# A change to a kernel

A Trainium2 kernel in raw Bass. Each change is traced through the code before it is run; then its result is given, and at the end why.

## The inputs

From the reference program:

~~~python
D_MODEL = 1024
BATCH = 1
SEQ = 512
DEPTH = 1
HEAD_DIM = 64
D_MIX = D_MODEL
D_ATTN = D_MIX // 2
D_SGU = D_MIX - D_ATTN
N_ATTN_HEADS = D_ATTN // HEAD_DIM
N_SGU_GROUPS = D_SGU // HEAD_DIM
SGU_GROUP_DIM = D_SGU // N_SGU_GROUPS
D_IN_PROJ = 3 * D_ATTN + 2 * D_SGU
DILATED_BRANCHES = ((128, 1), (512, 4), (2048, 16))
SGU_CHUNK = 128
D_FF = 4 * D_MODEL
N_REL_BUCKETS = 32
REL_MAX_DISTANCE = 1024
RMS_EPS = 1e-6
LN_EPS = 1e-5
NEG_INF = -1e30
DEPTH_2 = 2
CHUNK = 64
EPS = 1e-6
D_CONV = D_MODEL // 2
N_CONV_GROUPS = 4
CONV_WIDTH = 31
D_POOL = D_MODEL // 2
POOL_WINDOWS = (2, 4, 8, 16)
N_POOL_GROUPS = len(POOL_WINDOWS)
POOL_GROUP = D_POOL // N_POOL_GROUPS
HG_HEADS = 8
HG_DK = D_MODEL // HG_HEADS
HG_DV = HG_DK
D_HG = HG_HEADS * HG_DK
D_FF_2 = -(-8 * D_MODEL // (3 * 256)) * 256
N_EVEN = (DEPTH_2 + 1) // 2
N_ODD = DEPTH_2 // 2
_drawn_inputs = setup_inputs
def setup_inputs(seed=0):
    out = dict(first_inputs(seed))
    for name, value in second_inputs(seed + 1).items():
        if name != "x":
            out[name + "_2"] = value
    return out
def setup_inputs(seed=0):
    import zlib
    import numpy as np
    out = dict(_drawn_inputs(seed))
    spreads = {}
    factors = {'sgu_ln_b': 4.551,
     'cp_dw_b_2': 8.0,
     'cp_ln_g_2': 3.489,
     'cp_ln_b_2': 8.0,
     'cp_pool_scale_2': 2.801,
     'hg_gn_g_2': 3.664}
    for name, (base, spread) in spreads.items():
        noise = np.random.default_rng([zlib.crc32(name.encode()), seed]).standard_normal(out[name].shape)
        drawn = base * np.exp(spread * noise) if base else spread * noise
        out[name] = __import__('jax').numpy.asarray(drawn.astype(out[name].dtype))
    for name, factor in factors.items():
        out[name] = (out[name] * factor).astype(out[name].dtype)
    return out
~~~

## The kernel

This version passes the check below. Parts that the changes do not touch are left out, as marked.

~~~python
import math
from contextlib import ExitStack
import numpy as np
import concourse.bass as bass
from concourse import mybir
ALU = mybir.AluOpType
ACT = mybir.ActivationFunctionType
F32 = mybir.dt.float32
F32R = mybir.dt.float32r
I32 = mybir.dt.int32
P = 128
SEQ = 512
D = 1024
KT = D // P
# ... lines 15 to 66 left out
for _name, _n in VECTORS:
    COL[_name] = sum(n for _, n in VECTORS[:len(COL)])
N_VEC = sum(n for _, n in VECTORS)
# ... lines 70 to 91 left out
    def before(self, name, tag, turn=0):
# ... lines 93 to 132 left out
def build(nc, x, w, vec, sgu_w, sgu_b, rel_bias, dw_w, pool_w, ident_c, onehot_c, lnmult_c,
          poolinv_c, mask_c, diag_c, shifted_c, fold_c, scratch, phased, out):
    banks = bank_plan()
    nth, before = banks.nth, banks.before
    with ExitStack() as ctx:
# ... lines 138 to 141 left out
        ident = sb("ident", [P, P])
# ... lines 143 to 150 left out
        h_hi = sb("h_hi", [P, KT, SEQ], F32R)
        h_lo = sb("h_lo", [P, KT, SEQ], F32R)
# ... lines 153 to 170 left out
        m_hi = sb("m_hi", [P, KT, SEQ], F32R)
        m_lo = sb("m_lo", [P, KT, SEQ], F32R)
# ... lines 173 to 263 left out
        ps = ctx.enter_context(nc.psum_tensor("ps", [P, 8, 512], F32))
# ... lines 265 to 292 left out
        hi_ready = sem("hi_ready")
        lo_ready = sem("lo_ready")
# ... lines 295 to 414 left out
        def _(sp):
            for t in range(TT):
                sp.dma_start(xin[:, t, :], x[t * P:(t + 1) * P, :]).then_inc(x_in[t], 16)
                if t == 0:
                    sp.dma_start(ident[:, :], ident_c).then_inc(gains_in, 16)
# ... lines 420 to 537 left out
        def _(pool):
# ... lines 539 to 593 left out
            for j in range(4):
                pool.wait_ge(pout_hi, j + 1)
                pool.tensor_tensor(m_lo[:, 4 + j, :], pout[:, j, :], m_hi[:, 4 + j, :].bitcast(F32), ALU.subtract)\
# ... lines 597 to 614 left out
        def _(act):
# ... lines 616 to 648 left out
            def h_parts(n, i, ready, name, off=0, units={}):
                for k in range(KT):
# ... lines 651 to 654 left out
                    act.activation(h_hi[:, k, :], xT[:, k, :], ACT.Copy, scale=vecs[:, c:c + 1]).then_inc(hi_ready, 1)
                    square(i, k, xT[:, k, :])
            def h_parts_late_squares(n, i, name, first):
                squares = {0: (0,), 1: (1,), 4: (2,), 5: (3,), 6: (4, 5), 7: (6, 7)}
                for k in range(KT):
# ... lines 660 to 662 left out
                    if k == 0:
                        act.wait_ge(x_half, n)
                        act.activation(h_hi[:, 0, first_cols], xT[:, 0, first_cols], ACT.Copy, scale=vecs[:, c:c + 1])
                    cols = slice(0, SEQ) if k else second_cols
                    act.wait_ge(x_ready, KT * (n - 1) + k + 1)
                    act.activation(h_hi[:, k, cols], xT[:, k, cols], ACT.Copy, scale=vecs[:, c:c + 1]).then_inc(hi_ready, 1)
# ... lines 669 to 692 left out
            def first_hi(k):
                act.wait_ge(h32_ready, k + 1)
                act.activation(h_hi[:, k, :], bank("start", ("tmp", k % 2)), ACT.Copy).then_inc(hi_ready, 1)
# ... lines 696 to 750 left out
            def pair_high(p):
                act.wait_ge(filled[7], nth("att", "o", p))
                act.activation(tile_of(m_hi, p), bank("att", "o"), ACT.Copy).then_inc(o_hi, 1)
            def attend(p, u_count, units, before_it, following=None):
# ... lines 755 to 783 left out
                act.activation(tile_of(m_hi, 4 + p), ug[:, :], ACT.Copy).then_inc(sg_hi, 1)
# ... lines 785 to 834 left out
            def ffn_up(j0, g, turn_of_bank, par, turn=0, per=0, begin=0, middle=None):
# ... lines 836 to 840 left out
                for m in range(4):
                    act.wait_ge(drained[banks.bank(stage, ("m", m))], nth(stage, ("m", m), turn_of_bank))
                    act.activation(m_hi[:, 4 * par + m, :], relu[:, m % 2, :], ACT.Square).then_inc(hid_hi, 1)
# ... lines 844 to 914 left out
            def pool_out(j):
# ... lines 916 to 921 left out
                act.activation(m_hi[:, 4 + j, :], pout[:, j, :], ACT.Copy).then_inc(pout_hi, 1)
# ... lines 923 to 943 left out
            for j in range(4):
# ... lines 945 to 949 left out
                act.activation(m_hi[:, j, :], csq[:, j, :], ACT.Copy).then_inc(cs_hi, 1)
# ... lines 951 to 954 left out
            def glu(layer):
                first, stage = U_GLU[layer], f"glu{layer}"
                done = 2 * GLU_GROUPS * layer
                def up(j0, g, par, turn, per, middle=None, begin=0):
# ... lines 959 to 965 left out
                    for i in range(2):
                        act.wait_ge(ghid_ready, g * 2 + (done + i + 1))
                        act.activation(m_hi[:, 2 * par + i, :], ghid[:, i, :], ACT.Copy).then_inc(ghid_hi, 1)
# ... lines 969 to 1007 left out
            def head_out(n):
                act.wait_ge(ho_ready, n + 1)
                act.activation(tile_of(m_hi, n), ho[:, :], ACT.Copy).then_inc(ho_hi, 1)
# ... lines 1011 to 1067 left out
            h_parts(5, 7, out_done_is("hgout"), "norm_ffn_g_2", KT, {5: (U_GLU[1], 0)})
            glu(1)
            for k in range(KT):
                glu_x(1)(k)
                square(8, k, xT[:, k, :])
                c = COL["final_g_2"] + k
                act.activation(yT[:, k, :], xT[:, k, :], ACT.Copy, scale=vecs[:, c:c + 1]).then_inc(y_ready, 1)
            act.wait_ge(filled[3], nth("end", "sum"))
            act.activation(yrs[:, :], bank("end", "sum")[:, 0:TT], ACT.Ln, bias=eps6[:, :], scale=1.0 / D)\
                .then_inc(drained[3], 1)
            act.wait_ge(drained[3], nth("end", "sum"))
            act.activation(yrs[:, :], yrs[:, :], ACT.Exp, scale=-0.5).then_inc(yrs_ready, 1)
            act.wait_ge(yrs_ready, 1)
            for t, h in OUT_ORDER[0::2]:
                b = banks.bank("end", ("y", t, h))
                act.wait_ge(filled[b], nth("end", ("y", t, h)))
                act.activation(otok[:, t, h * D // 2:(h + 1) * D // 2], ps[:, b, :], ACT.Copy, scale=yrs[:, t:t + 1])\
                    .then_inc(drained[b], 1)
        @block.tensor
        def _(pe):
            def unit(first, j, xh, xl, kts, stage, tags, starts, stops, turn=0, per=0, order=(0, 1, 2, 3), use=None,
                     wait_tile=None, by_tile=None, part=slice(0, 8), begun=None):
                use = turn if use is None else use
                by_tile = stops if by_tile is None else by_tile
                u = first + j
                s = u % RING
                pe.wait_ge(unit_lo, turn * per + (u + 1))
                begun = part.start > 0 if begun is None else begun
                tiles = [(a, m) for m in order for a in range(2)] if by_tile else [(a, m) for a in range(2) for m in order]
                for a, m in tiles[part]:
                    if wait_tile and m == order[0]:
                        wait_tile(a)
                    b = banks.bank(stage, tags[m])
                    if starts and a == 0:
                        pe.wait_ge(drained[b], before(stage, tags[m], use))
                    for i, (wt, xt) in enumerate(((wlo, xh), (whi, xl), (whi, xh))):
                        last = stops and a == 1 and i == 2
                        mm = pe.matmul(ps[:, b, :], wt[:, s, a, m * P:(m + 1) * P], xt[:, kts[a], :],
                                       start=starts and a == 0 and i == 0, stop=last)
                        if not begun:
                            mm.then_inc(unit_begun, 1)
                            begun = True
                        if last:
                            mm.then_inc(filled[b], 1)
            def unit_high_first(first, j, kts, stage, tags, n, order):
                u = first + j
                s = u % RING
                pe.wait_ge(unit_lo, u + 1)
                for a in range(2):
                    pe.wait_ge(hi_ready, KT * n + kts[a] + 1)
                    for m in order:
                        b = banks.bank(stage, tags[m])
                        if j == 0 and a == 0:
                            pe.wait_ge(drained[b], before(stage, tags[m]))
                        for i, wt in enumerate((wlo, whi)):
                            mm = pe.matmul(ps[:, b, :], wt[:, s, a, m * P:(m + 1) * P], h_hi[:, kts[a], :],
                                           start=j == 0 and a == 0 and i == 0, stop=False)
                            if m == order[0] and a == 0 and i == 0:
                                mm.then_inc(unit_begun, 1)
                    pe.wait_ge(lo_ready, KT * (n - 1) + kts[a] + 1)
                    for m in order:
                        b = banks.bank(stage, tags[m])
                        last = j == 3 and a == 1
                        mm = pe.matmul(ps[:, b, :], whi[:, s, a, m * P:(m + 1) * P], h_lo[:, kts[a], :],
                                       start=False, stop=last)
                        if last:
                            mm.then_inc(filled[b], 1)
            def group(first, j0, stage, tags, turn=0, per=0, order=(0, 1, 2, 3), use=None, n=None, between=None,
                      halfway=None, half=3):
                for j in range(4):
                    def tile(a, j=j):
                        k = 2 * j + a
                        if n == 0:
                            pe.wait_ge(h32_lo, k + 1)
                        else:
                            pe.wait_ge(lo_ready, KT * (n - 1) + k + 1)
                    for part in (slice(0, 4), slice(4, 8)) if j == half and halfway else (slice(0, 8),):
                        unit(first, j0 + j, h_hi, h_lo, (2 * j, 2 * j + 1), stage, tags, j == 0, j == 3, turn, per, order,
                             use, tile if n is not None else None, j == 3 and n is None, part)
                        if halfway and part.stop == 4:
# ... lines 1148 to 1156 stand in the diff
                if i == 1:
                    pe.wait_ge(sq_used, KT * i - 1)
                    pe.matmul(ps[:, b, :], ones[:, :], ss[:, :], start=True, stop=False)
                    pe.wait_ge(sq_ready, KT * i)
                    pe.matmul(ps[:, b, :], ones[:, :], sq[:, 1, :], start=False, stop=True).then_inc(filled[b], 1)
                elif i == 3:
                    pe.wait_ge(sq_used, KT * i - 2)
                    pe.matmul(ps[:, b, :], ones[:, :], ss[:, :], start=True, stop=False)
                    pe.wait_ge(sq_ready, KT * i - 1)
                    pe.matmul(ps[:, b, :], ones[:, :], sq[:, 0, :], start=False, stop=False)
                    pe.wait_ge(sq_ready, KT * i)
                    pe.matmul(ps[:, b, :], ones[:, :], sq[:, 1, :], start=False, stop=True).then_inc(filled[b], 1)
                elif i >= 5:
                    pe.wait_ge(round_ones_set, 1)
                    pe.wait_ge(ss_top_ready, i - 4)
                    pe.matmul(ps[:, b, :], round_ones[:, :], ss_parts[:, 0, :], start=True, stop=False)
                    pe.wait_ge(ss_rest_ready, i - 4)
                    pe.matmul(ps[:, b, :], round_ones[:, :], ss_parts[:, 1, :], start=False, stop=True).then_inc(filled[b], 1)
                else:
                    pe.wait_ge(sq_used, KT * i)
                    pe.matmul(ps[:, b, :], ones[:, :], ss[:, :], start=True, stop=True).then_inc(filled[b], 1)
            up_tags = [("m", m) for m in range(4)]
            pe.wait_ge(set_up, 1)
            for _ in range(8):
                pe.matmul(ps[:, 0, 0:P], ones[:, :], ones[:, :], start=True, stop=True)
            pe.wait_ge(gains_in, 16 * 2)
            pe.transpose(bank("start", "vec")[:, 0:N_VEC], vrows[:, :], ident[0:N_VEC, 0:N_VEC]).then_inc(filled[4], 1)
            def x_turned(t, tiles):
                for k in tiles:
                    if t == 0:
                        pe.wait_ge(drained[k], before("start", ("x", k)))
                    mm = pe.transpose(ps[:, k, t * P:(t + 1) * P], xin[:, t, k * P:(k + 1) * P], ident[:, :])
                    if t == TT - 1:
                        mm.then_inc(filled[k], 1)
            early = (4, 0, 5, 6, 1, 2, 3)
            pe.wait_ge(x_in[0], 16)
            x_turned(0, early)
            for t in range(1, TT):
                pe.wait_ge(x_in[t], 16)
                x_turned(t, early)
            pe.wait_ge(drained[4], before("start", "rs"))
            for t in range(TT):
                pe.wait_ge(xdiag_ready, t + 1)
                mm = pe.matmul(ps[:, 4, t * P:(t + 1) * P], ones[:, :], xdiag[:, t, :], start=True, stop=True)
            mm.then_inc(filled[4], 1)
            def unit_high_part_first(j):
                s = (U_ZV + j) % RING
                pe.wait_ge(unit_hi, U_ZV + j + 1)
                for a in range(2):
                    k = 2 * j + a
                    pe.wait_ge(hi_ready, k + 1)
                    for m in range(4):
                        if j == 0 and a == 0:
                            pe.wait_ge(drained[m], before("zv", ("m", m)))
                        mm = pe.matmul(ps[:, m, :], whi[:, s, a, m * P:(m + 1) * P], h_hi[:, k, :],
                                       start=j == 0 and a == 0, stop=False)
                        if a == 0 and m == 0:
                            mm.then_inc(unit_begun, 1)
                    pe.wait_ge(h32_lo, k + 1)
                    for m in range(4):
                        pe.matmul(ps[:, m, :], whi[:, s, a, m * P:(m + 1) * P], h_lo[:, k, :], start=False, stop=False)
                    pe.wait_ge(unit_lo, U_ZV + j + 1)
                    for m in range(4):
                        last = j == 3 and a == 1
                        mm = pe.matmul(ps[:, m, :], wlo[:, s, a, m * P:(m + 1) * P], h_hi[:, k, :], start=False, stop=last)
                        if last:
                            mm.then_inc(filled[m], 1)
            pe.wait_ge(rel_in, 16 * 3)
            for i in range(2):
                mm = pe.matmul(bank("start", "rel")[32 * i:32 * i + N_HEADS, :], relb[:, 0:N_HEADS], onehot[:, i * 512:(i + 1) * 512],
                               start=True, stop=True)
            mm.then_inc(filled[7], 1)
            unit_high_part_first(0)
            for t in range(TT):
                x_turned(t, (7,))
            for j in range(1, 4):
                unit_high_part_first(j)
            pe.wait_ge(small_in, 16 * 2)
            pe.wait_ge(drained[5], before("small", "taps"))
            pe.transpose(bank("small", "taps")[:, 0:4 * TAPS], trows[:, :], ident[0:4 * TAPS, 0:4 * TAPS])\
                .then_inc(filled[5], 1)
            for i in range(2):
                pe.wait_ge(drained[4 + i], before("small", f"ws{i}"))
                for g in range(4):
                    mm = pe.transpose(ps[:, 4 + i, g * P:(g + 1) * P], wsin[:, 4 * i + g, :], ident[:, :])
# ... lines 1242 to 1252 left out
            for j in range(4):
                pe.wait_ge(drained[4 + j], before("sgu", ("vt", j)))
                pe.wait_ge(sgu_y, j + 1)
                for t in range(TT):
                    mm = pe.transpose(ps[:, 4 + j, t * P:(t + 1) * P], gv[:, j, t * P:(t + 1) * P], ident[:, :])
# ... lines 1258 to 1275 left out
                    pe.wait_ge(k_zero, 2)
                    pe.wait_ge(qk_lo, p * 4 + (2 * e + 2))
                pe.wait_ge(drained[b], before("att", ("s", i), p))
                pe.matmul(ps[:, b, :], q_parts[:, e, cols], k_lo[:, e, :], start=True, stop=False)
                pe.matmul(ps[:, b, :], q_parts[:, e, cols], k_his[:, e, :], start=False, stop=True).then_inc(filled[b], 1)
            def values_turned(p):
                pe.wait_ge(drained[2], nth("qkv0", ("m", 2)) + p)
                pe.wait_ge(drained[6], before("att", "vtok", p))
                for t in range(TT):
                    mm = pe.transpose(ps[:, 6, t * P:(t + 1) * P], vT[:, t * P:(t + 1) * P], ident[:, :])
                mm.then_inc(filled[6], 1)
            def values(p):
                pe.wait_ge(drained[6], nth("att", ("t", 6), p))
                pe.wait_ge(drained[7], before("att", "o", p))
                for k in range(TT):
                    for e in range(2):
                        mm = pe.matmul(ps[own_rows(e), 7, :], vtok[:, k * P + HEAD_DIM * e:k * P + HEAD_DIM * (e + 1)],
                                       probT[:, e, k, :], start=k == 0, stop=k == TT - 1)
                mm.then_inc(filled[7], 1)
            def attend(p, piece, before_it, following=None,
                       cuts=(0, 2, 4, 6, 8, 10, 12, 14, 16, 18, 20, 22, 24, 28, 30, 32)):
                def dense(n):
                    lo, hi = cuts[n], cuts[n + 1]
                    for j in range(4):
                        part = slice(max(lo - 8 * j, 0), min(hi - 8 * j, 8))
                        if part.start < part.stop:
                            piece(j, part)
                def turn(i):
                    b, s = 6 + i % 2, banks.bank("att", ("s", i))
                    pe.wait_ge(drained[s], nth("att", ("s", i), p))
                    pe.wait_ge(drained[b], before("att", ("t", i), p))
                    for k in range(TT):
                        mm = pe.transpose(ps[:, b, k * P:(k + 1) * P], prob[:, i % 2, k * P:(k + 1) * P], ident[:, :])
                    mm.then_inc(filled[b], 1)
                if before_it is not None:
                    values(before_it)
                values_turned(p)
                dense(0)
                for i in range(6):
                    scores(i + 2, p)
                    dense(1 + 2 * i)
                    turn(i)
                    if i < 5:
                        dense(2 + 2 * i)
                dense(12)
                turn(6)
                dense(13)
                turn(7)
                if following is not None:
                    scores(0, following)
                dense(14)
                if following is not None:
                    scores(1, following)
            def head_units(j0, j, part, turn=0, per=0):
                unit(U_QKV + j0, j, h_hi, h_lo, (2 * j, 2 * j + 1), "qkv", up_tags, j == 0, j == 3, turn, per,
                     use=turn + (j0 // 4 - 1), part=part)
            order = ((4, 5), (0, 1), (6, 7), (2, 3))
            def out_unit(first, stage, j, part=slice(0, 8), wait_tile=None, by_tile=None):
                h = j // 4
                unit(first, j, m_hi, m_lo, order[j % 4], stage, [("h", h, m) for m in range(4)], j % 4 == 0, j % 4 == 3,
                     part=part, wait_tile=wait_tile, by_tile=by_tile)
            def wout_early(j, part):
                if j == 0:
                    pe.wait_ge(sg_lo, 2)
                if j == 1:
                    pe.wait_ge(drained[7], nth("att", "o", 1))
                if j == 2:
                    pe.wait_ge(sg_lo, 4)
                out_unit(U_WOUT, "wout", j, part)
            scores(0, 0)
            scores(1, 0)
            mixes()
            attend(0, lambda j, part: head_units(4, j, part), None, 1)
            with pe.Fori(0, PAIRS - 2) as r:
                attend(r + 1, lambda j, part: head_units(8, j, part, r, 4), r, r + 2)
            attend(PAIRS - 1, wout_early, PAIRS - 2, None, (0, 2, 4, 5, 7, 8, 10, 11, 13, 14, 15, 16, 17, 20, 21, 24))
            values(PAIRS - 1)
            out_unit(U_WOUT, "wout", 3, wait_tile=lambda a: pe.wait_ge(drained[7], nth("att", "o", PAIRS - 2 + a)),
                     by_tile=False)
            for j in range(4, 8):
# ... lines 1356 to 1362 stand in the diff
                for j in range(4):
                    h, i = j // 2, j % 2
                    def tile(a):
                        pe.wait_ge(hid_lo, g * 4 + (2 * i + a + 1))
                    kt = 4 * par + 2 * i
                    unit(U_FFN, j0 + j, m_hi, m_lo, (kt, kt + 1), "ffndown", [("d", h, m) for m in range(4)],
                         i == 0, i == 1, turn, per, use=g, wait_tile=tile)
            def norm_after(i, last):
                return lambda j: norm_sum(i) if j == last else None
            for j in range(4):
                unit_high_first(U_FFN, j, (2 * j, 2 * j + 1), "ffn0", up_tags, 1, (0, 1, 2, 3))
            norm_sum(2)
            with pe.Fori(0, FFN_GROUPS // 2 - 1) as i:
                ffn_up(4, i * 2, i, 16)
                ffn_down(8, i * 2, 0, i, 16)
                ffn_up(12, i * 2 + 1, i, 16)
                ffn_down(16, i * 2 + 1, 1, i, 16)
            ffn_up(8 * FFN_GROUPS - 12, FFN_GROUPS - 2)
            ffn_down(8 * FFN_GROUPS - 8, FFN_GROUPS - 2, 0)
# ... lines 1382 to 1388 stand in the diff
            group(U_CPIN, 4, "cpin", [("g", 2, m) for m in range(4)])
            group(U_CPIN, 8, "cpin", [("g", 1, m) for m in range(4)], order=(3, 1, 2, 0))
            def pool_product(j):
                b = banks.bank("cpin", ("pool", j))
                pe.wait_ge(drained[b], before("cpin", ("pool", j)))
                pe.wait_ge(pdiff_ready, j + 1)
                pe.matmul(ps[:, b, :], poolw[:, j, :], pdiff[:, j, :], start=True, stop=True).then_inc(filled[b], 1)
            def conv_phases(e):
                b = banks.bank("cpin", ("conv", e))
                pe.wait_ge(drained[b], before("cpin", ("conv", e)))
                pe.wait_ge(phase_in[e], 16)
                for g in range(PHASES):
                    for s in range(SHIFTS):
                        mm = pe.matmul(ps[:, b, g * P:(g + 1) * P], conv_tables[e][:, g * SHIFTS + s, :],
                                       blocks[:, e, g, LAG - s:LAG - s + P], start=s == 0, stop=s == SHIFTS - 1)
                mm.then_inc(filled[b], 1)
            def cpout(j, part=slice(0, 8), begun=None):
                h, kt = CPOUT_ORDER[j]
                def tile(a):
                    pe.wait_ge(cs_lo, kt + a + 1)
                unit(U_CPOUT, j, m_hi, m_lo, (kt, kt + 1), "cpout", [("h", h, m) for m in range(4)], kt == 4, kt == 2,
                     wait_tile=tile if j in (4, 5) else None, by_tile=kt == 2 or j in (2, 3), part=part, begun=begun)
            pe.wait_ge(set_up, 6)
            pe.wait_ge(table_ready, 2 * PHASES)
            conv_phases(0)
            pe.wait_ge(poolw_in, 16)
            for j in range(4):
                pool_product(j)
            conv_phases(1)
            pe.wait_ge(pout_lo, 2)
            cpout(0)
            pe.wait_ge(pout_lo, 4)
            cpout(1, slice(0, 4))
            b = banks.bank("cpin", "mean")
            pe.wait_ge(drained[b], before("cpin", "mean"))
            pe.wait_ge(csum_step, 3)
            pe.matmul(bank("cpin", "mean"), ones[:, :], csum[:, :], start=True, stop=True).then_inc(filled[b], 1)
            cpout(1, slice(4, 8))
            cpout(2, slice(0, 4))
            cpout(3, slice(0, 4), True)
            b = banks.bank("cpin", "var")
            pe.wait_ge(drained[b], before("cpin", "var"))
            pe.wait_ge(csum_step, 6)
            pe.matmul(bank("cpin", "var"), ones[:, :], csum[:, :], start=True, stop=True).then_inc(filled[b], 1)
            cpout(2, slice(4, 8))
            cpout(3, slice(4, 8), False)
            for j in range(4, 8):
                cpout(j)
            def glu(layer, n):
                first, stage = U_GLU[layer], f"glu{layer}"
                done = 2 * GLU_GROUPS * layer
                def up(j0, g, turn, per):
                    group(first, j0, stage, up_tags, turn, per, (0, 2, 1, 3), g)
                def down(j0, g, par, turn, per):
                    for h in range(2):
                        def tile(a):
                            pe.wait_ge(ghid_lo, g * 2 + (done + a + 1))
                        unit(first, j0 + h, m_hi, m_lo, (2 * par, 2 * par + 1), stage,
                             [("d", h, m) for m in range(4)], True, True, turn, per, use=g, wait_tile=tile)
                group(first, 0, stage, up_tags, 0, 0, (0, 2, 1, 3), 0, n, norm_after(5 + 2 * layer, 2))
                with pe.Fori(0, GLU_GROUPS // 2) as i:
                    up(4, i * 2 + 1, i, 12)
                    down(8, i * 2, 0, i, 12)
                    up(10, i * 2 + 2, i, 12)
                    down(14, i * 2 + 1, 1, i, 12)
                down(6 * GLU_GROUPS - 2, GLU_GROUPS - 1, 0, 0, 0)
            glu(0, 3)
            head_order = (1, 3, 0, 2)
            group(U_HGIN, 0, "hgin", up_tags, order=head_order, n=4, between=norm_after(6, 2))
            def head_sum(n, in_parts=True):
                pe.wait_ge(drained[4], before("hg", "sum", n))
                if in_parts:
                    pe.wait_ge(round_ones_set, 1)
                    pe.wait_ge(hsq_top_ready, n + 1)
                    pe.matmul(ps[:, 4, :], round_ones[:, :], hsq_top[:, :], start=True, stop=False)
                    pe.wait_ge(hsq_rest_ready, n + 1)
                    pe.matmul(ps[:, 4, :], round_ones[:, :], hsq_rest[:, :], start=False, stop=True).then_inc(filled[4], 1)
                else:
                    pe.wait_ge(hsq_ready, n + 1)
                    pe.matmul(ps[:, 4, :], ones[:, :], hsq[:, :], start=True, stop=True).then_inc(filled[4], 1)
            def core(n, dense, before_it, between=((4, 6), (6, 9), (9, 12), (12, 15), (15, 17), (17, 19), (19, 21), (21, 23),
# ... lines 1470 to 1477 left out
                for t in range(TT):
                    mm = pe.transpose(ps[:, 5, t * P:(t + 1) * P], iT[:, t * P:(t + 1) * P], ident[:, :])
# ... lines 1480 to 1498 left out
                for t in range(3):
                    mm = pe.transpose(ps[:, 5, t * P:(t + 1) * P], kk[:, t * P:(t + 1) * P], ident[:, :])
# ... lines 1501 to 1506 left out
                for w_ in range(2):
                    mm = pe.transpose(ps[:, 7, w_ * P:(w_ + 1) * P], score[:, w_, 0, :], ident[:, :])
# ... lines 1509 to 1531 left out
            def head_tiles(j0, turn=0, per=0, use=None):
                def piece(j, part):
                    unit(U_HGIN + j0, j, h_hi, h_lo, (2 * j, 2 * j + 1), "hgin", up_tags, j == 0, j == 3, turn, per,
# ... lines 1535 to 1539 left out
            def hgout(j, part=slice(0, 8), order=(0, 1, 2, 3)):
# ... lines 1541 to 1543 left out
                unit(U_HGOUT, j, m_hi, m_lo, (kt, kt + 1), "hgout", [("h", h, m) for m in range(4)], kt == 0, kt == 6,
# ... lines 1545 to 1552 left out
            def out_half(h, t):
                b = banks.bank("end", ("y", t, h))
                pe.wait_ge(drained[b], before("end", ("y", t, h)))
                for k in range(4):
                    pe.wait_ge(y_ready, 4 * h + k + 1)
                    mm = pe.transpose(ps[:, b, k * P:(k + 1) * P], yT[:, 4 * h + k, t * P:(t + 1) * P], ident[:, :])
# ... lines 1559 to 1572 left out
        def _(dve):
# ... lines 1574 to 1580 left out
            def lo_part(n, k, name, off=0):
                dve.wait_ge(hi_ready, KT * n + k + 1)
                dve.scalar_tensor_tensor(out=h_lo[:, k, :], in0=xT[:, k, :], scalar=col(name, off + k),
                                         in1=h_hi[:, k, :].bitcast(F32), op0=ALU.mult, op1=ALU.subtract)\
# ... lines 1585 to 1633 left out
            def token_scales(t):
                dve.wait_ge(xrs_ready, 2 * t + 2)
                dve.tensor_scalar(xdiag[:, t, :], ident[:, :], xrs[:, t:t + 1], None, ALU.mult).then_inc(xdiag_ready, 1)
# ... lines 1637 to 1669 left out
            def first_lo(k):
                dve.wait_ge(hi_ready, k + 1)
                dve.tensor_tensor(h_lo[:, k, :], bank("start", ("tmp", k % 2)), h_hi[:, k, :].bitcast(F32), ALU.subtract)\
# ... lines 1673 to 1755 left out
            def sgu_low(p):
                dve.wait_ge(sg_hi, p + 1)
                dve.tensor_tensor(tile_of(m_lo, 4 + p), ug[:, :], tile_of(m_hi, 4 + p).bitcast(F32), ALU.subtract)\
# ... lines 1759 to 1765 left out
            def pair_low(p):
                dve.wait_ge(o_hi, p + 1)
                dve.tensor_tensor(m_lo[:, p, :], ps[:, 7, :], m_hi[:, p, :].bitcast(F32), ALU.subtract)\
# ... lines 1769 to 1849 left out
            def ffn_up(g, turn_of_bank, par):
# ... lines 1851 to 1856 left out
                def parts(m):
# ... lines 1858 to 1862 left out
                    dve.tensor_tensor(m_lo[:, 4 * par + m, :], hid[:, m % 2, :], m_hi[:, 4 * par + m, :].bitcast(F32),
# ... lines 1864 to 1988 left out
            for j in range(4):
                dve.wait_ge(cs_hi, j + 1)
                dve.tensor_tensor(m_lo[:, j, :], csq[:, j, :], m_hi[:, j, :].bitcast(F32), ALU.subtract).then_inc(cs_lo, 1)
# ... lines 1992 to 1999 left out
            def glu(layer, finish):
# ... lines 2001 to 2003 left out
                def up(g, par):
# ... lines 2005 to 2015 left out
                    for i in range(2):
                        dve.wait_ge(ghid_ready, g * 2 + (done + i + 1))
                        dve.wait_ge(ghid_hi, g * 2 + (done + i + 1))
                        dve.tensor_tensor(m_lo[:, 2 * par + i, :], ghid[:, i, :], m_hi[:, 2 * par + i, :].bitcast(F32),
# ... lines 2020 to 2067 left out
            def head_low(n):
                dve.wait_ge(ho_hi, n + 1)
                dve.tensor_tensor(tile_of(m_lo, n), ho[:, :], tile_of(m_hi, n).bitcast(F32), ALU.subtract).then_inc(ho_lo, 1)
# ... lines 2071 to 2187 left out
def constants():
# ... lines 2189 to 2206 left out
    return {
        "ident": np.eye(P, dtype=np.float32),
# ... lines 2209 to 2217 left out
def kernel(**inputs):
# ... lines 2219 to 2231 left out
    vec = take("in_vectors", np.concatenate([get[name].reshape(-1, P) for name, _ in VECTORS]))
# ... lines 2233 to 2241 left out
    rest += [take("const_" + name, c[name]) for name in ("ident", "onehot", "lnmult", "poolinv", "mask", "diag")]
# ... lines 2243 to 2249 left out
~~~

## The check

Each version is built for the chip and then run in the instruction-level simulator with its race detector on. The run must end, and the outputs must be finite and agree with the reference within bounds. A version can fail by a data race, a semaphore race, a deadlock, NaN or inf, wrong values, a read of memory that it has not written, or a refusal by the build. The simulator fills memory that was never written with NaN and refuses most reads of bytes that still belong to an earlier tile.

## Change 1, to the kernel above

~~~diff
--- before.py
+++ after.py
@@ -1148,9 +1148,11 @@
                             halfway()
                     if between:
                         between(j)
-            def keep_clock(b, n):
-                for _ in range(n):
-                    pe.matmul(ps[:, b, 0:P], ident[:, :], ident[:, :], start=True, stop=True)
+            def keep_clock(b, runs):
+                for columns, n in runs:
+                    for i in range(n):
+                        pe.matmul(ps[:, b, 0:columns], h_hi[:, 4 + i % 4, 0:P], h_lo[:, i % 4, 0:columns],
+                                  start=True, stop=True)
             def norm_sum(i):
                 b = banks.bank(f"norm{i}", "sum")
                 pe.wait_ge(drained[b], before(f"norm{i}", "sum"))
@@ -1356,7 +1358,7 @@
                 out_unit(U_WOUT, "wout", j)
             norm_sum(1)
             pe.wait_ge(drained[3], nth("wout", ("h", 0, 3)))
-            keep_clock(3, 12)
+            keep_clock(3, ((SEQ // 2, 10), (P, 10)))
             def ffn_up(j0, turn_of_bank, turn=0, per=0):
                 group(U_FFN, j0, "ffnup", up_tags, turn, per, use=turn_of_bank)
             def ffn_down(j0, g, par, turn=0, per=0):
@@ -1382,7 +1384,7 @@
             ffn_down(8 * FFN_GROUPS - 4, FFN_GROUPS - 1, 1)
             norm_sum(3)
             pe.wait_ge(drained[1], nth("ffnup", ("m", 1), FFN_GROUPS - 2))
-            keep_clock(1, 12)
+            keep_clock(1, ((3 * SEQ // 4, 8), (SEQ // 2, 6)))
             for j in range(4):
                 unit_high_first(U_CPIN, j, (2 * j, 2 * j + 1), "cpin", [("g", 0, m) for m in range(4)], 2, (3, 1, 2, 0))
             norm_sum(4)
~~~

### Trace

1. The diff, hunk by hunk.
- Hunk 1: `keep_clock(b, runs)` replaces the `ident` by `ident` product. Stationary operand is `h_hi[:, 4 + i % 4, 0:P]`, moving operand `h_lo[:, i % 4, 0:columns]`, output `ps[:, b, 0:columns]`. No wait, no increment.
- Hunk 2: after `norm_sum(1)`, bank 3 gets 10 matmuls of 256 columns and 10 of 128.
- Hunk 3: after `norm_sum(3)`, bank 1 gets 8 of 384 and 6 of 256.

2. Are the operands legal? Both are F32R in SBUF on 128 partitions, the pair that `unit_high_first` mixes with F32R weights. Stationary width is 128, moving width at most 384, and the output takes 1024 or 1536 bytes of a 2 KiB bank. The Trainium skill's page on PSUM allows 512 fp32 per matmul. `i % 4` gives moving tiles 0..3 and stationary tiles 4..7; with 10 trips, i=9 gives tiles 5 and 1. All lie inside KT = 8, so no bound is crossed.

3. Were those bytes ever written? `first_hi(k)` and `first_lo(k)` fill whole tiles of `h_hi` and `h_lo`, and the zv and head units read them before wout. They hold finite data, so an unwritten read closes.

4. Does the wider output hurt PSUM? Bank 3 is guarded by `pe.wait_ge(drained[3], nth("wout", ("h", 0, 3)))`, bank 1 by the ffnup wait. The next group in bank 1 begins with `start=j == 0 and a == 0 and i == 0`, and the next in bank 3, `norm_sum(2)`, with `start=True`. The Trainium skill (PSUM) says `first_mm` clears the bits of the whole bank and overwrites, and matmuls start and complete in program order. Up to 384 junk columns are overwritten by 512-column products, so values and bits close.

5. The inputs are no longer constants. Who writes them next, near the first call? ACT: `act.activation(h_hi[:, k, cols], xT[:, k, cols], ...)` after `act.wait_ge(x_ready, KT * (n - 1) + k + 1)`. For n=1 that is x_ready 1 to 8. DVE: `lo_part(1, k)` writes `h_lo[:, k, :]` after hi_ready 8 + k + 1, that is 9, 10, 11, 12 for the four tiles read.

6. Could those writes all have happened before `keep_clock`? Norm 1 precedes norm 2, and `unit_high_first(U_FFN, ..., 1, ...)` waits for hi_ready 9 only after `keep_clock`. The squares are numbered 8 per norm: `norm_sum(1)` needs sq_ready 8 and `norm_sum(3)` needs 24. `h_parts(5, 7, ...)` ties a part to its own norm, and `norm_after(5 + 2 * layer, 2)` and `norm_after(6, 2)` sum inside the consuming group. Norms 1 and 3 stand apart, as sums taken before x is updated; the lines that update x are left out. On that reading the n=1 parts are written downstream of `filled` from `norm_sum(1)`, whose increment precedes `keep_clock` in PE order.

7. Does anything make those writers wait until the new matmuls have read? The matmul statement ends at `start=True, stop=True)` with no `then_inc`. The filled increment of `norm_sum(1)` covers PE work up to that matmul only. The next printed PE increment is `unit_begun` on the first ffn0 matmul, behind hi_ready 9. DVE's printed waits for `h_lo[:, 0, :]` are hi_ready 9 alone, which comes from ACT. Thus PE at i=0 reads `h_lo[:, 0, 0:256]` and `h_hi[:, 4, 0:128]` with no path to the writes of the same tiles.

8. Would an unseen ring wait cover it? Lines 660 to 662 are left out. They cannot require ffn0's `unit_begun` before `h_hi[:, 0, :]`, since PE needs hi_ready 9 first. A later wait could cover `h_hi` tile 4, but nothing printed in `lo_part` orders `h_lo` tile 0. Being quick in time supplies no semaphore edge.

9. Middle and last trips: i=5 in the first run reads tiles 5 and 1, and the last of the second run (i=9) again 5 and 1 with 128 columns. Each meets the same writers. The second call has the same shape: reads after `norm_sum(3)`, then ACT and DVE write the n=2 parts, with PE waiting at hi_ready 17 only afterwards.

10. Can it hang? No wait or increment is added or removed, so semaphore counts are unchanged and no cycle forms.

11. The old operand `ident` was constant at that point, so its unguarded reads were harmless. The new reads leave a write-after-read hazard on `h_lo` and `h_hi` against DVE and ACT. The products are thrown away, so the values should survive; the detector should report the unordered pair first, at the first `keep_clock`. The residual doubt is in the omitted ordering lines.

Verdict before the run: it fails with a data race (chance of passing: 12 in 100).

### Result

The version failed with a data race.

~~~text
RaceCondition: Single-core race (core 0)
WRITE(h_lo) without proper synchronization with prior op READ(h_lo) which is PE instruction #1029, but this WRITE is only synchronized with PE instructions through #1020.
Prior Instruction I-4086 :  PE Matmult out=[dt.float32@ps_set+1536:[[4096, 128], [1, 256]]] in=[dt.float32r@h_lo_set:[[4096, 128], [1, 256]], dt.float32r@h_hi_set+2048:[[4096, 128], [1, 128]]] start_tensor_calc=True stop_tensor_calc=True tile_size=(128, 128) tile_position=(0, 0) 
Current Instruction I-8481 : DVE TensorScalarPtr wait:S[hi_ready]>=9 out=[dt.float32r@h_lo_set:[[4096, 128], [1, 512]]] in=[dt.float32@xT_set:[[4096, 128], [1, 512]], dt.float32@vecs_set+16:[[128, 128], [1, 1]], dt.float32@h_hi_set:[[4096, 128], [1, 512]]] op0=AluOpType.mult reverse0=False op1=AluOpType.subtract reverse1=False apply_transpose=False is_tensor_scalar_addr=False is_scalar_tensor_tensor=True is_tensor_tensor_scan=False negate_second_output=False  update:S[lo_ready]++1
~~~

## Trying a fix

Step 7 found it: PE #1029 reads `h_lo` tile 0 and `h_hi` tile 4 (+2048) into bank 3 (+1536); DVE's write, behind `hi_ready`>=9, is synchronized through PE #1020 only. Both calls need operands whose next writers wait on later PE products: `m_hi` and `m_lo`.

~~~diff
--- before.py
+++ after.py
@@ -1152,5 +1152,5 @@
                 for columns, n in runs:
                     for i in range(n):
-                        pe.matmul(ps[:, b, 0:columns], h_hi[:, 4 + i % 4, 0:P], h_lo[:, i % 4, 0:columns],
+                        pe.matmul(ps[:, b, 0:columns], m_hi[:, 4 + i % 4, 0:P], m_lo[:, i % 4, 0:columns],
                                   start=True, stop=True)
             def norm_sum(i):
~~~

The wout and ffndown units have already waited for these F32R tiles. Their next printed writers follow the ffn0 products at the first call, and the pool and conv products at the second, so PE increments issued after `keep_clock` should order them. Counts and space stay the same. The remaining risk is an omitted writer of `m_hi` or `m_lo`, or a bank hazard from the wider output; both look small. Chance of passing: 92 in 100.

The patched version passed the check.

The run confirms that the race is gone; no run tested either call alone, and the patched version was not run on a chip. The patch cures the fault and gives up only the choice of `h_hi` and `h_lo`; column widths and trip counts stay. "Both calls need operands" is too strong: a `then_inc` with waits in the writers could also do. That the next printed writers follow the ffn0 products at the first call, and the pool and conv products at the second, rests partly on left-out lines.

## Why change 1 failed

The rule, from the checker's message, is that a write needs a semaphore path from every earlier read of its bytes by another engine, even where the product is discarded; an increment on later work of the reading engine can carry that path. For the patched reads the path comes from later PE increments, since matmuls complete in program order (the Trainium skill's page on TensorE). Before the change `ident` protected these lines as a constant. On a chip the products are thrown away, since each bank's next group opens with `start=True`; only the checker objects. Not run.

The trace in hindsight. The forecast was right, and step 7 decided it. One detail is false: step 2 gives the output as 1024 or 1536 bytes, but the 128-column products of the first call take 512; all fit the bank, so nothing rested on it. Step 6 rested on left-out lines for when x is updated, and step 8 argued around the waits before the ACT write; the wait and the bound in the message settle both for `h_lo` tile 0. The races at the other tiles, on `h_hi` and at the second call were not shown by a run of their own; the patched version has none of them, because it no longer reads `h_hi` or `h_lo` there.

To carry over. When a clock-keeping matmul without an increment changes from constant operands to working buffers, find each buffer's next writer and check that its wait depends on PE work issued after that matmul, even if the product is discarded.
